# A change to a kernel

A Trainium2 kernel in Tile. Each change is traced through the code before it is run; then its result is given, and at the end why.

## The inputs

From the reference program:

~~~python
D_MODEL = 1024
BATCH = 1
SEQ = 4096
DEPTH = 1
MIX_WIDTH = D_MODEL
CONV_WIDTH = MIX_WIDTH // 2
ATTN_HEADS = 8
HEAD_DIM = (MIX_WIDTH - CONV_WIDTH) // ATTN_HEADS
ATTN_WIDTH = ATTN_HEADS * HEAD_DIM
CONV_K = 3
DILATED_CONFIGS = ((128, 1), (512, 4), (2048, 16))
Q_BLOCK = 128
NUM_BUCKETS = 32
MAX_DISTANCE = 1024
EPS = 1e-6
NEG = -1e30
kernel_name = "hybrid_shortconv_dilated_attn_block"
_drawn_inputs = setup_inputs
def setup_inputs(seed: int = 0) -> dict:
    key = jax.random.key(seed)
    ks = jax.random.split(key, 9)
    proj_cols = 4 * CONV_WIDTH + 4 * ATTN_WIDTH
    x = jax.random.normal(ks[0], (BATCH, SEQ, D_MODEL), jnp.float32)
    norm_w = 1.0 + 0.05 * jax.random.normal(ks[1], (D_MODEL,), jnp.float32)
    w_in = jax.random.normal(ks[2], (D_MODEL, proj_cols), jnp.float32) * D_MODEL ** -0.5
    conv_w = jax.random.normal(ks[3], (CONV_K, CONV_WIDTH), jnp.float32) * CONV_K ** -0.5
    conv_b = 0.01 * jax.random.normal(ks[4], (CONV_WIDTH,), jnp.float32)
    q_norm_w = 1.0 + 0.05 * jax.random.normal(ks[5], (HEAD_DIM,), jnp.float32)
    k_norm_w = 1.0 + 0.05 * jax.random.normal(ks[6], (HEAD_DIM,), jnp.float32)
    rel_bias = 0.5 * jax.random.normal(ks[7], (NUM_BUCKETS, ATTN_HEADS), jnp.float32)
    w_out = jax.random.normal(ks[8], (MIX_WIDTH, D_MODEL), jnp.float32) * MIX_WIDTH ** -0.5
    return {"x": x, "norm_w": norm_w, "w_in": w_in, "conv_w": conv_w, "conv_b": conv_b,
            "q_norm_w": q_norm_w, "k_norm_w": k_norm_w, "rel_bias": rel_bias, "w_out": w_out}
def setup_inputs(seed=0):
    import zlib
    import numpy as np
    out = dict(_drawn_inputs(seed))
    spreads = {}
    factors = {'conv_b': 8.0, 'q_norm_w': 8.0, 'k_norm_w': 8.0, 'rel_bias': 3.227}
    for name, (base, spread) in spreads.items():
        noise = np.random.default_rng([zlib.crc32(name.encode()), seed]).standard_normal(out[name].shape)
        drawn = base * np.exp(spread * noise) if base else spread * noise
        out[name] = __import__('jax').numpy.asarray(drawn.astype(out[name].dtype))
    for name, factor in factors.items():
        out[name] = (out[name] * factor).astype(out[name].dtype)
    return out
~~~

## The kernel

This version passes the check below. Parts that the changes do not touch are left out, as marked.

~~~python
import math
from contextlib import ExitStack
import concourse.bass as bass
import concourse.tile as tile
from concourse import mybir
from concourse._compat import with_exitstack
import concourse._compat as _compat
def _warn_once_fixed(msg, *args, **kwargs):
    kwargs.pop("level", None)
_compat.warn_once_per_call_stack = _warn_once_fixed
_compat.log.warn_once_per_call_stack = _warn_once_fixed
F32 = mybir.dt.float32
F32R = mybir.dt.float32r
F16 = mybir.dt.float16
I32 = mybir.dt.int32
AF = mybir.ActivationFunctionType
OP = mybir.AluOpType
AX = mybir.AxisListType
PSUM = bass.MemoryType.PSUM
DRAM = bass.MemoryType.DRAM
S = 4096
D = 1024
WC = 4 * D
H = 8
DH = 64
KT = D // 128
NT = S // 128
DILS = (1, 4, 16)
HALF = 64
NBK = 32
EPS = 1e-6
RW = 2 * (DH + 2)
P_SCALE = 16384.0
V_SCALE = 1024.0
QK_SCALE = 1024.0
BIG = 3.0e38
VEC = 383
def dap(t, off, dims):
    return bass.AP(tensor=t.tensor, offset=t.offset + off, ap=[list(d) for d in dims])
@with_exitstack
def tile_hybrid_block(
    ctx: ExitStack,
    tc: tile.TileContext,
    x: bass.AP,
    norm_w: bass.AP,
    w_in: bass.AP,
    conv_w: bass.AP,
    conv_b: bass.AP,
    q_norm_w: bass.AP,
    k_norm_w: bass.AP,
    rel_bias: bass.AP,
    w_out: bass.AP,
    onehot: bass.AP,
    out: bass.AP,
):
    nc = tc.nc
    ctx.enter_context(tc.manual_schedule())
    xf = x.rearrange("b s d -> (b s) d")
    of = out.rearrange("b s d -> (b s) d")
    dram = ctx.enter_context(tc.tile_pool(name="dram", bufs=1, space=DRAM))
    hT_d = [dram.tile([128, KT, 256], F32, name=f"hT{c}") for c in range(16)]
    qs_d = dram.tile([H, 128, S], F16, name="qs_d")
    ks_d = dram.tile([H, 128, S], F16, name="ks_d")
    v_d = dram.tile([S, H, 128], F16, name="v_d")
# ... lines 65 to 74 stand in the diff
    cvec = consts.tile([128, DH], F32, name="cvec")
    cw = consts.tile([128, 4, 4], F32, name="cw")
    wh = [wpool.tile([128, 512], F32R, name=f"wh{i}") for i in range(16)]
    wl = [wpool.tile([128, 512], F32R, name=f"wl{i}") for i in range(16)]
    hbh = [wpool.tile([128, KT, 256], F32R, name=f"hbh{i}") for i in range(2)]
    hbl = [wpool.tile([128, KT, 256], F32R, name=f"hbl{i}") for i in range(2)]
    def split(hi, lo, src, hi_eng, lo_eng):
        if hi_eng is nc.scalar:
            nc.scalar.activation(hi, src, AF.Copy)
        else:
# ... lines 85 to 91 stand in the diff
        got = {}
        def dma(n):
            got[n] = stage_in(pieces[n][2])
# ... lines 95 to 114 stand in the diff
        for i in range(8 * g, 8 * g + 8):
            kt, j = i // 2, i % 2
            src = w_out[kt * 128:(kt + 1) * 128, j * 512:(j + 1) * 512]
# ... lines 118 to 123 stand in the diff
    wl2 = [pa.tile([128, 512], F32R, name=f"wl2_{i}") for i in range(16)]
    vinv = pa.tile([128, 512], F32, name="vinv")
    mhalf = pa.tile([128, H], F32, name="mhalf")
    nc.vector.memset(mhalf, -0.5)
    XT = {}
    def load_x(t):
        XT[t] = pa.tile([128, D], F32, name="xt", bufs=2)
        nc.sync.dma_start(XT[t], xf[t * 128:(t + 1) * 128, :])
    load_x(0)
    nwc = pa.tile([128, KT], F32, name="nwc")
    nc.sync.dma_start(nwc, dap(norm_w, 0, [[1, 128], [128, KT]]))
# ... lines 135 to 141 stand in the diff
    ones = pa.tile([128, 128], F32R, name="ones")
    nc.vector.tensor_scalar(ones, jp, 0.0, 1.0, op0=OP.mult, op1=OP.add)
    def w_in_piece(cg, kt):
# ... lines 145 to 170 stand in the diff
        for g in range(2):
            p = ps.tile([128, 4, 128], F32, name=f"pxt{g}")
# ... lines 173 to 179 stand in the diff
            nc.gpsimd.tensor_tensor(lo[:, s], h32, hi[:, s].bitcast(F32), op=OP.subtract)
            nc.sync.dma_start(hT_d[t // 2][:, s, half], h32)
        HT[t] = (hi, lo)
    def mm(ts, j, hi_w, lo_w):
        out = [ps.tile([128, 512], F32, name=f"pd{(j + n) % 4}") for n in range(len(ts))]
        for kt in range(KT):
            for p, t in zip(out, ts):
                hi, lo = HT[t]
                nc.tensor.matmul(p, hi[:, kt, :], hi_w[kt], start=kt == 0, stop=False)
                nc.tensor.matmul(p, hi[:, kt, :], lo_w[kt], start=False, stop=False)
# ... lines 190 to 207 stand in the diff
    def stacks(t, which):
        p = ps.tile([128, H, 128], F16, name="pst", bufs=2)
        q16 = Q16.pop((t, which))
        for h in range(H):
            nc.tensor.transpose(p[:, h, :], q16[:, h, :], ident16)
        e = pa.tile([128, H, 128], F16, name="ste", bufs=2)
        nc.scalar.activation(e, p, AF.Copy)
        dst = qs_d if which == "q" else ks_d
        nc.sync.dma_start(dap(dst, t * 128, [[S, 128], [128 * S, H], [1, 128]]), e)
    def post_v(t, p):
        v16 = pa.tile([128, H, 128], F16, name="h16v")
        pv = p.rearrange("p (h d) -> p h d", h=H)
        nc.scalar.activation(v16[:, :, 0:DH], pv, AF.Copy)
        nc.vector.tensor_tensor(v16[:, :, DH:128], pv, v16[:, :, 0:DH], op=OP.subtract)
        nc.sync.dma_start(v_d[t * 128:(t + 1) * 128], v16)
    def post_z(t, p):
        th = pa.tile([128, 512], F32, name="wk", bufs=3)
        nc.scalar.activation(th, p, AF.Tanh, scale=0.5)
        sz = pa.tile([128, 512], F32, name="sz")
# ... lines 227 to 336 stand in the diff
        nc.sync.dma_start(cw[:, :, j], dap(conv_w, j * 512, [[1, 128], [128, 4]]))
    nc.sync.dma_start(cw[:, :, 3], dap(conv_b, 0, [[1, 128], [128, 4]]))
    nc.vector.tensor_scalar(cw, cw, 0.5, None, op0=OP.mult)
    HP = {}
    def load_h(n, g):
        if n < 32:
            h32 = pb.tile([128, 2, 256], F32, name="hb32", bufs=2)
            nc.sync.dma_start(h32, hT_d[n % 16][:, 2 * g:2 * g + 2])
            HP[n, g] = h32
    def split_h(n, g):
        if n < 32:
            s = slice(2 * g, 2 * g + 2)
            split(hbh[n % 2][:, s], hbl[n % 2][:, s], HP.pop((n, g)), nc.vector, nc.gpsimd)
    MB, GB = {}, {}
    bg = []
    todo = []
    def conv_tail(c, cg, m, gt):
        w = 257 if c == 15 else 256
        cc = pb.tile([128, 257], F32, name="cc")
        cy = pb.tile([128, 257], F32, name="cy", bufs=2)
        k = cw[:, cg, :]
        a = 1 if c == 0 else 0
        t0 = c * 256 - 1
        def f0():
            nc.vector.tensor_scalar(cc[:, :w], m[:, 0:w], k[:, 0:1], k[:, 3:4], op0=OP.mult, op1=OP.add)
        def f1():
            nc.vector.scalar_tensor_tensor(cc[:, :w], m[:, 1:1 + w], k[:, 1:2], cc[:, :w], op0=OP.mult, op1=OP.add)
        def f2():
            nc.vector.scalar_tensor_tensor(cc[:, :w], m[:, 2:2 + w], k[:, 2:3], cc[:, :w], op0=OP.mult, op1=OP.add)
            nc.gpsimd.tensor_tensor(cy[:, :w], cc[:, :w], gt[:, :w], op=OP.mult)
# ... lines 367 to 375 stand in the diff
            for g in range(2):
                cg = 2 * sweep + g
                m = pb.tile([128, 259], F32, name=f"mb{g}", bufs=2)
                gt = pb.tile([128, 257], F32, name=f"gb{g}", bufs=2)
                if c == 0:
                    nc.vector.memset(m[:, 0:2], 0.0)
                    nc.vector.memset(gt[:, 0:1], 0.0)
                else:
                    nc.vector.tensor_copy(m[:, 0:2], MB[g][:, 256:258])
                    nc.vector.tensor_copy(gt[:, 0:1], GB[g][:, 256:257])
                if c == 15:
                    nc.vector.memset(m[:, 258:259], 0.0)
                MB[g], GB[g] = m, gt
                cu = cs = None
                for e, j in enumerate((0, 2, 3, 1)):
                    p = ps.tile([128, 256], F32, name="pc", bufs=3)
                    for kt in range(KT):
                        wj = slice(j * 128, j * 128 + 128)
                        w_h, w_l = wh[g * 8 + kt][:, wj], wl[g * 8 + kt][:, wj]
                        nc.tensor.matmul(p, w_h, hi[:, kt, :], start=kt == 0, stop=False)
                        nc.tensor.matmul(p, w_h, lo[:, kt, :], start=False, stop=False)
                        nc.tensor.matmul(p, w_l, hi[:, kt, :], start=False, stop=kt == KT - 1)
                        if kt < KT - 1:
                            yield
                    if j == 0:
                        cu = pb.tile([128, 256], F32, name="cu")
                        nc.scalar.activation(cu, p, AF.Copy)
                    elif j == 2:
                        nc.vector.tensor_tensor(m[:, 2:258], p, cu, op=OP.mult)
                    elif j == 3:
                        ct = pb.tile([128, 256], F32, name="ct")
                        nc.scalar.activation(ct, p, AF.Tanh, scale=0.5)
                        cs = pb.tile([128, 256], F32, name="cs")
                        nc.vector.scalar_tensor_tensor(cs, ct, 1.0, p, op0=OP.add, op1=OP.mult)
                    else:
                        nc.vector.tensor_tensor(gt[:, 1:257], p, cs, op=OP.mult)
                        todo.extend(conv_tail(c, cg, m, gt))
                    if g == 0:
                        split_h(n + 1, e)
                        load_h(n + 1 + (e + 2) // 4, (e + 2) % 4)
                    yield
                if c == 15:
                    bg.extend(conv_w_tasks(1, g) if sweep == 0 else w_out_tasks(g))
    dense = conv_gen()
    state = dict(done=False, owed=0.0)
    def fill(n):
        state["owed"] += n
        while state["owed"] >= 1.0 and not state["done"]:
            state["owed"] -= 1.0
            if bg:
                bg.pop(0)()
            if todo:
                todo.pop(0)()
            try:
                next(dense)
            except StopIteration:
                state["done"] = True
    qs = [pb.tile([128, S], F16, name=f"qs{i}") for i in range(2)]
    ks = [pb.tile([128, S], F16, name=f"ks{i}") for i in range(2)]
    kx = [pb.tile([128, S], F16, name=f"kx{i}") for i in range(2)]
    bt = pb.tile([128, 3, 2, 256], F32, name="bt")
    def load_bias(pr, g):
        for i in range(2):
            nc.sync.dma_start(bt[:, g, i, :], dap(bv_d, ((2 * pr + i) * 3 + g) * 128 * VEC + 127, [[VEC - 1, 128], [1, 256]]))
    def load_stacks(pr, a, b):
        c = slice(a, b)
        for i in range(2):
            h = 2 * pr + i
            nc.sync.dma_start(qs[i][:, c], qs_d[h, :, c])
            nc.sync.dma_start(ks[i][:, c], ks_d[h, :, c])
            nc.sync.dma_start(kx[i][0:64, c], ks_d[h, 64:128, c])
            nc.sync.dma_start(kx[i][64:128, c], ks_d[h, 0:64, c])
    VR = H * 128
    def v_rows(pr, tok, dims):
        return dap(v_d, tok * VR + pr * 256, dims)
    def load_v(pr, g, grp):
        d = DILS[g]
        vt = pb.tile([128, 12, 256], F16, name="vt", bufs=2)
        if d == 16:
            r = grp * 4
            nc.sync.dma_start(vt[0:64, 0:4, :], v_rows(pr, r, [[16 * VR, 64], [VR, 4], [1, 256]]))
            nc.sync.dma_start(vt[:, 4:8, :], v_rows(pr, 16 * 64 + r, [[16 * VR, 128], [VR, 4], [1, 256]]))
            nc.sync.dma_start(vt[0:64, 8:12, :], v_rows(pr, 16 * 192 + r, [[16 * VR, 64], [VR, 4], [1, 256]]))
        elif d == 4:
            r = grp
            nc.sync.dma_start(vt[0:64, 0, :], v_rows(pr, r, [[4 * VR, 64], [1, 256]]))
            nc.sync.dma_start(vt[:, 1:8, :], v_rows(pr, 4 * 64 + r, [[4 * VR, 128], [512 * VR, 7], [1, 256]]))
            nc.sync.dma_start(vt[0:64, 8, :], v_rows(pr, 4 * 960 + r, [[4 * VR, 64], [1, 256]]))
        else:
            lo = 1 if grp == 0 else 0
            hi = 8 if grp == 3 else 9
            nc.sync.dma_start(vt[:, lo:hi, :], v_rows(pr, 128 * (8 * grp + lo) - 64, [[VR, 128], [128 * VR, hi - lo], [1, 256]]))
            if grp == 0:
                nc.sync.dma_start(vt[0:64, 0, :], v_rows(pr, 0, [[VR, 64], [1, 256]]))
            if grp == 3:
                nc.sync.dma_start(vt[0:64, 8, :], v_rows(pr, S - 64, [[VR, 64], [1, 256]]))
        return vt
    groups = [(pr, g, grp) for pr in range(4) for g in (0, 2, 1) for grp in range(4)]
    units = []
    for gi, (pr, g, grp) in enumerate(groups):
        d = DILS[g]
        for b in range(8):
            if d == 16:
                r, n, nb = grp * 4 + b // 2, b % 2, 2
                vidx = (b // 2 + 4 * n, b // 2 + 4 * n + 4)
            elif d == 4:
                r, n, nb, vidx = grp, b, 8, (b, b + 1)
            else:
                r, n, nb, vidx = 0, 8 * grp + b, 32, (b, b + 1)
            first, last = n == 0, n == nb - 1
            units.append(dict(pr=pr, g=g, d=d, grp=grp, gi=gi, b=b, r=r, q0=128 * n,
                              k0=128 * n - (0 if first else 64), kn=256 - 64 * first - 64 * last,
                              b0=64 if first else 0, vidx=vidx,
                              parts=[(0, 64 if first else 128), (64 if first else 128, 64 if last else 128)]))
    VT, OT, ST = {}, {}, {}
    def cols(d, r, a, n):
        return slice(r + d * a, r + d * (a + n - 1) + 1, d)
    def qk(u):
        U = units[u]
        if U["b"] == 0:
            OT[U["gi"]] = pb.tile([128, 8, 2, DH + 2], F32, name="ot", bufs=2)
        ot = OT[U["gi"]]
        p = ps.tile([128, 2, 256], F32, name="pS", bufs=2)
        L = pb.tile([128, 2, 256], F32, name="L", bufs=3)
        kn, b = U["kn"], U["b"]
        qc, kc = cols(U["d"], U["r"], U["q0"], 128), cols(U["d"], U["r"], U["k0"], kn)
        for i in range(2):
            nc.tensor.matmul(p[:, i, 0:kn], qs[i][:, qc], ks[i][:, kc], start=True, stop=False)
            nc.tensor.matmul(p[:, i, 0:kn], qs[i][:, qc], kx[i][:, kc], start=False, stop=True)
        for i in range(2):
            nc.vector.tensor_tensor_reduce(
                out=L[:, i, 0:kn], in0=p[:, i, 0:kn], in1=bt[:, U["g"], i, U["b0"]:U["b0"] + kn],
                scale=alpha, scalar=BIG, op0=OP.add, op1=OP.min, accum_out=ot[:, b, i, DH:DH + 1])
        for i in range(2):
            nc.scalar.activation(L[:, i, 0:kn], L[:, i, 0:kn], AF.Exp, scale=-1.0,
                                 bias=ot[:, b, i, DH:DH + 1], accum_out=ot[:, b, i, DH + 1:DH + 2])
        ST[u] = L
    def tr(u):
        U = units[u]
        L = ST[u]
        p = ps.tile([128, 2, 2, 128], F32, name="pT", bufs=2)
        hi = pb.tile([128, 2, 2, 128], F16, name="ph", bufs=2)
        lo = pb.tile([128, 2, 2, 128], F16, name="pl", bufs=2)
        for j, (c0, rows) in enumerate(U["parts"]):
            for i in range(2):
                nc.tensor.transpose(p[0:rows, j, i, :], L[:, i, c0:c0 + rows], identf)
        rr = [r for _, r in U["parts"]]
        pieces = [(128, slice(0, 2))] if rr == [128, 128] else [(rr[0], slice(0, 1)), (rr[1], slice(1, 2))]
        for rows, j in pieces:
            nc.scalar.activation(hi[0:rows, j], p[0:rows, j], AF.Copy, scale=P_SCALE)
        for rows, j in pieces:
            nc.vector.scalar_tensor_tensor(lo[0:rows, j], p[0:rows, j], P_SCALE, hi[0:rows, j],
                                           op0=OP.mult, op1=OP.subtract)
        ST[u] = (hi, lo)
    def av(u):
        U = units[u]
        hi, lo = ST.pop(u)
        vt = VT[U["gi"]]
        p = ps.tile([128, 2, DH], F32, name="pO")
        for i in range(2):
            seq = []
            for j, (_, rows) in enumerate(U["parts"]):
                v = vt[0:rows, U["vidx"][j], i * 128:i * 128 + 128]
                seq += [(hi[0:rows, j, i, :], v[:, 0:DH]), (hi[0:rows, j, i, :], v[:, DH:128]),
                        (lo[0:rows, j, i, :], v[:, 0:DH])]
            for n, (a, v) in enumerate(seq):
                nc.tensor.matmul(p[:, i, :], a, v, start=n == 0, stop=n == len(seq) - 1)
        ot = OT[U["gi"]]
        nc.scalar.activation(ot[:, U["b"], :, 0:DH], p, AF.Copy)
        if U["b"] == 7:
            g, grp, d = U["g"], U["grp"], U["d"]
            base, R = U["pr"] * RW, 4 * RW
            src = ot.rearrange("p b i e -> p b (i e)")
            if d == 16:
                for n in range(2):
                    dst = dap(o_d[g], (2048 * n + 4 * grp) * R + base, [[16 * R, 128], [R, 4], [1, RW]])
                    nc.sync.dma_start(dst, src[:, n:8:2, :])
            elif d == 4:
                nc.sync.dma_start(dap(o_d[g], grp * R + base, [[4 * R, 128], [512 * R, 8], [1, RW]]), src)
            else:
                nc.sync.dma_start(dap(o_d[g], 1024 * grp * R + base, [[R, 128], [128 * R, 8], [1, RW]]), src)
# ... lines 557 to 566 stand in the diff
    fill(start)
    qk(0)
    qk(1)
    for u in range(NU):
        U = units[u]
        if U["b"] == 0 and U["gi"] + 1 < len(groups):
            VT[U["gi"] + 1] = load_v(*groups[U["gi"] + 1])
        if u + 2 < NU:
            qk(u + 2)
        fill(per / 3)
        tr(u)
        fill(per / 3)
        if u > 0:
            av(u - 1)
        fill(per / 3)
        if state["done"]:
            for _ in range(4):
# ... lines 584 to 589 stand in the diff
                load_stacks(pr + 1, a, a + 1024)
                if U["b"] == 5:
                    load_stacks(pr + 1, 3072, S)
                    load_bias(pr + 1, 1)
            if U["grp"] == 0 and U["b"] == 0:
                load_bias(pr + 1, 0)
                load_bias(pr + 1, 2)
    av(NU - 1)
    while not state["done"]:
        fill(1)
    run_tasks(todo)
    run_tasks(bg)
    phB.close()
    pc = ctx.enter_context(tc.tile_pool(name="pc", bufs=1))
    ps = ctx.enter_context(tc.tile_pool(name="psC", bufs=1, space=PSUM))
    CL, Y, PR = {}, {}, {}
    def c_load(t):
        ot = pc.tile([128, 3, H, DH + 2], F32, name="co", bufs=4)
        r = slice(t * 128, (t + 1) * 128)
        yc = pc.tile([128, 4, 128], F32, name="cyc", bufs=4)
        nc.sync.dma_start(yc, dap(y_d, t * 128, [[S, 128], [128 * S, 4], [1, 128]]))
        for g in range(3):
            nc.sync.dma_start(ot[:, g].rearrange("p h e -> p (h e)"), o_d[g][r].rearrange("p a e -> p (a e)"))
        sz = pc.tile([128, 512], F32, name="csz", bufs=4)
        nc.sync.dma_start(sz, sz_d[r])
        xr = pc.tile([128, D], F32, name="cxr", bufs=4)
        nc.sync.dma_start(xr, xf[r])
        CL[t] = (ot, sz, yc, xr)
    def conv_part(t):
        yc = CL[t][2]
        hi = pc.tile([128, KT, 128], F32R, name="yh", bufs=3)
        lo = pc.tile([128, KT, 128], F32R, name="yl", bufs=3)
        split(hi[:, 0:4], lo[:, 0:4], yc, nc.scalar, nc.gpsimd)
        Y[t] = [hi, lo, None]
    def join(t):
        ot, sz, _, _ = CL[t]
        nm, dn = ot[:, :, :, DH], ot[:, :, :, DH + 1]
        mn = pc.tile([128, H], F32, name="jm", bufs=2)
        nc.vector.tensor_tensor(mn, nm[:, 0], nm[:, 1], op=OP.min)
        nc.vector.tensor_tensor(mn, mn, nm[:, 2], op=OP.min)
        w = pc.tile([128, 3, H], F32, name="jw", bufs=2)
        nc.vector.tensor_tensor(w, mn[:, None, :].to_broadcast([128, 3, H]), nm, op=OP.subtract)
        nc.scalar.activation(w, w, AF.Exp)
        dd = pc.tile([128, 3, H], F32, name="jd", bufs=2)
        nc.vector.tensor_tensor(dd, w, dn, op=OP.mult)
        den = pc.tile([128, H], F32, name="js", bufs=2)
        nc.vector.tensor_tensor(den, dd[:, 0], dd[:, 1], op=OP.add)
        nc.vector.tensor_tensor(den, den, dd[:, 2], op=OP.add)
        nc.vector.reciprocal(mn, den)
        nc.vector.tensor_tensor(w, w, mn[:, None, :].to_broadcast([128, 3, H]), op=OP.mult)
        a = []
        for g in range(3):
            ag = pc.tile([128, H, DH], F32, name=f"ja{g}", bufs=2)
            eng = nc.gpsimd if g == 2 else nc.vector
            eng.tensor_tensor(ag, ot[:, g, :, 0:DH], w[:, g, :, None].to_broadcast([128, H, DH]), op=OP.mult)
            a.append(ag)
        nc.vector.tensor_tensor(a[0], a[0], a[1], op=OP.add)
        nc.vector.tensor_tensor(a[0], a[0], a[2], op=OP.add)
        nc.vector.tensor_tensor(a[0], a[0], sz.rearrange("p (h e) -> p h e", h=H), op=OP.mult)
        Y[t][2] = a[0].rearrange("p h e -> p (h e)")
    def y_transpose(t):
        hi, lo, ya = Y[t]
        p = ps.tile([128, 4, 128], F32, name="py", bufs=2)
        for j in range(4):
            nc.tensor.transpose(p[:, j, :], ya[:, j * 128:(j + 1) * 128], identf)
        split(hi[:, 4:8], lo[:, 4:8], p, nc.scalar, nc.vector)
    def project(t, half):
        hi, lo, _ = Y[t]
        for j in range(2):
            if half == 0:
                PR[t, j] = ps.tile([128, 512], F32, name="pr", bufs=6)
            p = PR[t, j]
            for kt in range(4 * half, 4 * half + 4):
                w_h, w_l = wh[2 * kt + j], wl[2 * kt + j]
                nc.tensor.matmul(p, hi[:, kt, :], w_h, start=kt == 0, stop=False)
                nc.tensor.matmul(p, hi[:, kt, :], w_l, start=False, stop=False)
                nc.tensor.matmul(p, lo[:, kt, :], w_h, start=False, stop=kt == KT - 1)
        if half == 1:
            xr = CL.pop(t)[3]
            res = pc.tile([128, D], F32, name="res", bufs=2)
            for j in range(2):
                c = slice(j * 512, (j + 1) * 512)
                nc.vector.tensor_tensor(res[:, c], PR.pop((t, j)), xr[:, c], op=OP.add)
            nc.sync.dma_start(of[t * 128:(t + 1) * 128, :], res)
            Y.pop(t)
# ... lines 675 to 683 left out
    for t in range(NT):
        if t + 3 < NT:
            c_load(t + 3)
        if t + 2 < NT:
            conv_part(t + 2)
        if t >= 1 and t + 1 < NT:
            project(t + 1, 0)
        project(t, 1)
        if t + 1 < NT:
            y_transpose(t + 1)
        if t + 2 < NT:
            join(t + 2)
def _onehot():
    import numpy as np
    a = np.zeros((NBK + 1, 3, VEC), np.float32)
    hb, me = NBK // 2, NBK // 4
    for g, d in enumerate(DILS):
        for u in range(VEC):
            j = u - 191
            if abs(j) > HALF:
                a[NBK, g, u] = 1e30
# ... lines 705 to 709 left out
_INS = ['x', 'norm_w', 'w_in', 'conv_w', 'conv_b', 'q_norm_w', 'k_norm_w', 'rel_bias', 'w_out']
_OUTS = [((1, 4096, 1024), 'float32')]
def kernel(**inputs):
# ... lines 713 to 719 left out
    named = [(n, _np.ascontiguousarray(inputs[n])) for n in _INS] + [("onehot", _onehot())]
    for name, a in named:
        arrays[f"in_{name}_dram"] = a
        args.append(nc.dram_tensor(f"in_{name}_dram", a.shape, _mybir.dt.from_np(a.dtype), kind="ExternalInput").ap())
    for i, (shape, dtype) in enumerate(_OUTS):
        dt = _mybir.dt.from_np(_np.dtype(dtype))
        args.append(nc.dram_tensor(f"out_{i}_dram", shape, dt, kind="ExternalOutput").ap())
# ... lines 727 to 729 left out
    got = tuple(r.results[0][f"out_{i}_dram"] for i in range(len(_OUTS)))
    return got[0]
~~~

## The check

Each version is built for the chip and then run in the instruction-level simulator with its race detector on. The run must end, and the outputs must be finite and agree with the reference within bounds. A version can fail by a data race, a semaphore race, a deadlock, NaN or inf, wrong values, a read of memory that it has not written, or a refusal by the build. The simulator fills memory that was never written with NaN and refuses most reads of bytes that still belong to an earlier tile. Tile gives a tile its slot at its first write; tiles of one tag take their slots in the order in which the code first writes them, while other ready work may be reordered; a deadlock over slots is found when the kernel is built.

## Change 1, to the kernel above

~~~diff
--- before.py
+++ after.py
@@ -65,10 +65,11 @@
     sz_d = dram.tile([S, 512], F32, name="sz_d")
     y_d = dram.tile([4, 128, S], F32, name="y_d")
     o_d = [dram.tile([S, 4, RW], F32, name=f"o_d{g}") for g in range(3)]
+    vec_d = dram.tile([H, 3, VEC], F32, name="vec_d")
     bv_d = dram.tile([H, 3, 128, VEC], F32, name="bv_d")
     consts = ctx.enter_context(tc.tile_pool(name="consts", bufs=1))
     wpool = ctx.enter_context(tc.tile_pool(name="wpool", bufs=1))
-    stage = ctx.enter_context(tc.tile_pool(name="stage", bufs=3))
+    stage = [None]
     identf = consts.tile([128, 128], F32, name="identf")
     ident16 = consts.tile([128, 128], F16, name="ident16")
     alpha = consts.tile([128, 1], F32, name="alpha")
@@ -85,7 +86,7 @@
             hi_eng.tensor_copy(hi, src)
         lo_eng.tensor_tensor(lo, src, hi.bitcast(F32), op=OP.subtract)
     def stage_in(src):
-        st = stage.tile([128, 512], F32, name="wst")
+        st = stage[0].tile([128, 512], F32, name="wst")
         nc.sync.dma_start(st if len(src.ap) == 2 else st.rearrange("p (a b) -> p a b", a=src.ap[1][1]), src)
         return st
     def w_tasks(pieces):
@@ -95,20 +96,20 @@
         def spl(n):
             hi, lo, _, he, le = pieces[n]
             split(hi, lo, got.pop(n), he, le)
-        tasks = [lambda: dma(0), lambda: dma(1)]
+        tasks = [lambda n=n: dma(n) for n in range(3)]
         for n in range(len(pieces)):
             tasks.append(lambda n=n: spl(n))
-            if n + 2 < len(pieces):
-                tasks.append(lambda n=n: dma(n + 2))
+            if n + 3 < len(pieces):
+                tasks.append(lambda n=n: dma(n + 3))
         return tasks
-    def run_tasks(tasks):
-        for f in tasks:
-            f()
+    def run_tasks(tasks, n=None):
+        for _ in range(len(tasks) if n is None else min(n, len(tasks))):
+            tasks.pop(0)()
     def conv_w_tasks(sweep, g):
         pieces = []
         for kt in range(KT):
             src = dap(w_in, kt * 128 * WC + (2 * sweep + g) * 128, [[WC, 128], [512, 4], [1, 128]])
-            pieces.append((wh[g * 8 + kt], wl[g * 8 + kt], src, nc.scalar, nc.gpsimd))
+            pieces.append((wh[g * 8 + kt], wl[g * 8 + kt], src, nc.scalar, nc.gpsimd if kt % 2 else nc.vector))
         return w_tasks(pieces)
     def w_out_tasks(g):
         pieces = []
@@ -118,6 +119,7 @@
             pieces.append((wh[i], wl[i], src, nc.scalar, nc.gpsimd if i % 2 else nc.vector))
         return w_tasks(pieces)
     phA = ExitStack()
+    stage[0] = phA.enter_context(tc.tile_pool(name="stageA", bufs=4))
     pa = phA.enter_context(tc.tile_pool(name="pa", bufs=1))
     ps = phA.enter_context(tc.tile_pool(name="psA", bufs=1, space=PSUM))
     wh2 = [pa.tile([128, 512], F32R, name=f"wh2_{i}") for i in range(16)]
@@ -135,7 +137,7 @@
     cq = pa.tile([128, 3, DH], F32, name="cq")
     nc.sync.dma_start(cq[:, 0, :], dap(q_norm_w, 0, [[0, 128], [1, DH]]))
     nc.sync.dma_start(cq[:, 1, :], dap(k_norm_w, 0, [[0, 128], [1, DH]]))
-    jp = pa.tile([128, 128], I32, name="jp")
+    jp = pa.tile([128, 128], I32, name="wk", bufs=3)
     nc.gpsimd.iota(jp, pattern=[[1, 128]], base=0, channel_multiplier=-1)
     nc.vector.tensor_scalar(identf, jp, 0.0, None, op0=OP.is_equal)
     nc.vector.tensor_copy(ident16, identf)
@@ -145,26 +147,29 @@
         return w_in[kt * 128:(kt + 1) * 128, cg * 512:(cg + 1) * 512]
     def w_in_tasks(cg, hi, lo):
         return w_tasks([(hi[kt], lo[kt], w_in_piece(cg, kt), nc.scalar, nc.vector) for kt in range(KT)])
-    def rsqrt(ss, n, scale, mul, tag):
-        ms = pa.tile([128, n], F32, name="rs_m" + tag, bufs=2)
-        r0 = pa.tile([128, n], F32, name="rs_r" + tag, bufs=2)
-        tt = pa.tile([128, n], F32, name="rs_t" + tag, bufs=2)
+    def rsqrt1(ss, n, scale, tag):
+        ms = pa.tile([128, n], F32, name="rs_m" + tag, bufs=4)
+        r0 = pa.tile([128, n], F32, name="rs_r" + tag, bufs=4)
         nc.vector.tensor_scalar(ms, ss, scale, EPS, op0=OP.mult, op1=OP.add)
         nc.gpsimd.tensor_tensor(r0, ms, mhalf[:, :n], op=OP.pow)
+        return ms, r0
+    def rsqrt2(rs, mul):
+        ms, r0 = rs
+        tt = pa.tile(ms.shape, F32, name=f"rs_t{ms.shape[1]}", bufs=2)
         nc.vector.tensor_tensor(tt, r0, r0, op=OP.mult)
         nc.vector.tensor_tensor(tt, tt, ms, op=OP.mult)
         nc.vector.tensor_scalar(tt, tt, -0.5 * mul, 1.5 * mul, op0=OP.mult, op1=OP.add)
         nc.vector.tensor_tensor(r0, r0, tt, op=OP.mult)
         return r0
-    XN, HT = {}, {}
-    def stats(t):
-        xn = XT[t]
+    HT = {}
+    RX = {}
+    def stats1(t):
         sq = pa.tile([128, D], F16, name="xsq")
         ss = pa.tile([128, 1], F32, name="ssx", bufs=2)
-        nc.scalar.activation(sq, xn, AF.Square, accum_out=ss)
-        r = rsqrt(ss, 1, 1.0 / D, 1.0, "x")
-        nc.vector.tensor_scalar(xn, xn, r, None, op0=OP.mult)
-        XN[t] = xn
+        nc.scalar.activation(sq, XT[t], AF.Square, accum_out=ss)
+        RX[t] = rsqrt1(ss, 1, 1.0 / D, "x")
+    def stats2(t):
+        nc.vector.tensor_scalar(XT[t], XT[t], rsqrt2(RX.pop(t), 1.0), None, op0=OP.mult)
     def x_transpose(t):
         half = slice((t % 2) * 128, (t % 2) * 128 + 128)
         hi, lo = hbh[(t // 2) % 2][:, :, half], hbl[(t // 2) % 2][:, :, half]
@@ -173,7 +178,7 @@
             h32 = pa.tile([128, 4, 128], F32, name="h32", bufs=3)
             for k in range(4):
                 kt = 4 * g + k
-                nc.tensor.transpose(p[:, k, :], XN[t][:, kt * 128:(kt + 1) * 128], identf)
+                nc.tensor.transpose(p[:, k, :], XT[t][:, kt * 128:(kt + 1) * 128], identf)
             s = slice(4 * g, 4 * g + 4)
             nc.vector.tensor_tensor(h32, p, nwc[:, s, None].to_broadcast([128, 4, 128]), op=OP.mult)
             nc.scalar.activation(hi[:, s], h32, AF.Copy)
@@ -190,18 +195,22 @@
                 nc.tensor.matmul(p, lo[:, kt, :], hi_w[kt], start=False, stop=kt == KT - 1)
         return out
     Q16 = {}
-    def post_qk(t, which, p):
+    PQ = {}
+    def post_qk1(t, which, p):
         sq = pa.tile([128, 512], F32, name="wk", bufs=3)
         nc.scalar.activation(sq, p, AF.Square)
         ss = pa.tile([128, H], F32, name="ssq", bufs=2)
         nc.vector.tensor_reduce(ss, sq.rearrange("p (h d) -> p h d", h=H), axis=AX.X, op=OP.add)
-        r = rsqrt(ss, H, 1.0 / DH, 1.0 if which == "q" else QK_SCALE, "q")
+        PQ[t, which] = (p, rsqrt1(ss, H, 1.0 / DH, "q"))
+    def post_qk2(t, which):
+        p, rs = PQ.pop((t, which))
+        r = rsqrt2(rs, 1.0 if which == "q" else QK_SCALE)
         qn = pa.tile([128, H, DH], F32, name="wk", bufs=3)
         nc.vector.tensor_tensor(qn, p.rearrange("p (h d) -> p h d", h=H),
                                 r[:, :, None].to_broadcast([128, H, DH]), op=OP.mult)
         if which == "q":
             nc.vector.tensor_tensor(qn, qn, cvec[:, None, :].to_broadcast([128, H, DH]), op=OP.mult)
-        q16 = pa.tile([128, H, 128], F16, name="h16" + which, bufs=2 if which == "q" else 1)
+        q16 = pa.tile([128, H, 128], F16, name="h16" + which)
         nc.scalar.activation(q16[:, :, 0:DH], qn, AF.Copy)
         nc.vector.tensor_tensor(q16[:, :, DH:128], qn, q16[:, :, 0:DH], op=OP.subtract)
         Q16[t, which] = q16
@@ -227,110 +236,205 @@
         nc.vector.scalar_tensor_tensor(sz, th, 1.0, p, op0=OP.add, op1=OP.mult)
         nc.gpsimd.tensor_tensor(sz, sz, vinv, op=OP.mult)
         nc.sync.dma_start(sz_d[t * 128:(t + 1) * 128], sz)
-    def v_scale():
-        pcs = ps.tile([128, 512], F32, name="pxt0")
-        for kt in range(KT):
-            st = stage_in(w_in_piece(6, kt))
-            nc.scalar.activation(wh2[kt], st, AF.Abs, scale=nwc[:, kt:kt + 1])
-            nc.tensor.matmul(pcs, ones, wh2[kt], start=kt == 0, stop=kt == KT - 1)
-        vs = pa.tile([128, 512], F32, name="sz")
-        nc.vector.tensor_scalar(vinv, pcs, 1e-30, None, op0=OP.max)
-        nc.vector.reciprocal(vs, vinv)
-        nc.vector.tensor_scalar(vs, vs, V_SCALE, None, op0=OP.mult)
-        nc.vector.tensor_scalar(vinv, vinv, 0.5 / (V_SCALE * P_SCALE), None, op0=OP.mult)
-        return vs
-    def load_wv(vs):
-        for kt in range(KT):
-            st = stage_in(w_in_piece(6, kt))
-            nc.vector.tensor_tensor(st, st, vs, op=OP.mult)
-            split(wh2[kt], wl2[kt], st, nc.scalar, nc.vector)
-    def bias_rows():
-        rb = pa.tile([NBK + 1, H], F32, name="rb")
-        nc.vector.memset(rb, 1.0)
-        nc.sync.dma_start(rb[0:NBK, :], rel_bias)
-        ria = pa.tile([128, 1], F32, name="ria")
-        nc.vector.reciprocal(ria, alpha)
-        for g in range(3):
-            oh = pa.tile([128, 512], F32, name="wk", bufs=3)
-            bv = pa.tile([128, 512], F32, name="sz")
-            nc.sync.dma_start(oh[0:NBK + 1, 0:VEC], onehot[:, g, :])
-            p = ps.tile([128, 512], F32, name="pxt0")
-            nc.tensor.matmul(p[0:H, 0:VEC], rb, oh[0:NBK + 1, 0:VEC], start=True, stop=True)
-            nc.vector.tensor_scalar(bv[0:H, 0:VEC], p[0:H, 0:VEC], ria[0:H, :], BIG, op0=OP.mult, op1=OP.min)
-            nc.sync.dma_start(dap(bv_d, g * 128 * VEC, [[3 * 128 * VEC, H], [VEC, 128], [1, VEC]]),
-                              bv[0:H, None, 0:VEC].to_broadcast([H, 128, VEC]))
+    VS = {}
+    def v_scale_tasks():
+        pcs = ps.tile([128, 512], F32, name="pst", bufs=2)
+        got = {}
+        def dma(n):
+            got[n] = stage_in(w_in_piece(6, n))
+        def add(n):
+            nc.scalar.activation(wh2[n], got.pop(n), AF.Abs, scale=nwc[:, n:n + 1])
+        def fin():
+            for n in range(KT):
+                nc.tensor.matmul(pcs, ones, wh2[n], start=n == 0, stop=n == KT - 1)
+            vs = pa.tile([128, 512], F32, name="sz")
+            nc.vector.tensor_scalar(vinv, pcs, 1e-30, None, op0=OP.max)
+            nc.vector.reciprocal(vs, vinv)
+            nc.vector.tensor_scalar(vs, vs, V_SCALE, None, op0=OP.mult)
+            nc.vector.tensor_scalar(vinv, vinv, 0.5 / (V_SCALE * P_SCALE), None, op0=OP.mult)
+            VS[0] = vs
+        tasks = [lambda n=n: dma(n) for n in range(3)]
+        for n in range(KT):
+            tasks.append(lambda n=n: add(n))
+            if n + 3 < KT:
+                tasks.append(lambda n=n: dma(n + 3))
+        return tasks + [fin]
+    def w_v_tasks():
+        got = {}
+        def dma(n):
+            got[n] = stage_in(w_in_piece(6, n))
+        def spl(n):
+            st = got.pop(n)
+            nc.vector.tensor_tensor(st, st, VS[0], op=OP.mult)
+            split(wh2[n], wl2[n], st, nc.scalar, nc.vector)
+        tasks = [lambda n=n: dma(n) for n in range(3)]
+        for n in range(KT):
+            tasks.append(lambda n=n: spl(n))
+            if n + 3 < KT:
+                tasks.append(lambda n=n: dma(n + 3))
+        return tasks
+    rb = pa.tile([NBK + 1, H], F32, name="rb")
+    ria = pa.tile([128, 1], F32, name="ria")
+    def bias_rows(g):
+        if g == 0:
+            nc.vector.memset(rb, 1.0)
+            nc.sync.dma_start(rb[0:NBK, :], rel_bias)
+            nc.vector.reciprocal(ria, alpha)
+        oh = pa.tile([128, 512], F32, name="wk", bufs=3)
+        bv = pa.tile([128, 512], F32, name="sz")
+        nc.sync.dma_start(oh[0:NBK + 1, 0:VEC], onehot[:, g, :])
+        p = ps.tile([128, 512], F32, name="pxt0")
+        nc.tensor.matmul(p[0:H, 0:VEC], rb, oh[0:NBK + 1, 0:VEC], start=True, stop=True)
+        nc.vector.tensor_scalar(bv[0:H, 0:VEC], p[0:H, 0:VEC], ria[0:H, :], BIG, op0=OP.mult, op1=OP.min)
+        nc.sync.dma_start(vec_d[:, g, :], bv[0:H, 0:VEC])
+    def bias_copies(g):
+        nc.sync.dma_start(dap(bv_d, g * 128 * VEC, [[3 * 128 * VEC, H], [VEC, 128], [1, VEC]]),
+                          dap(vec_d, g * VEC, [[3 * VEC, H], [0, 128], [1, VEC]]))
     def first_chunk():
         for g in range(4):
             st = stage_in(hT_d[0][:, 2 * g:2 * g + 2])
             s = slice(2 * g, 2 * g + 2)
             split(hbh[0][:, s], hbl[0][:, s], st.rearrange("p (k a) -> p k a", k=2), nc.scalar, nc.vector)
-    stats(0)
+    def gains():
+        nc.vector.scalar_tensor_tensor(cq[:, 2, :], cq[:, 0, :], -0.125, cq[:, 1, :], op0=OP.mult, op1=OP.mult)
+        cab = pa.tile([128, DH], F32, name="cab")
+        nc.vector.scalar_tensor_tensor(cab, cq[:, 2, :], -1.0, cq[:, 2, :], op0=OP.mult, op1=OP.max)
+        cm = pa.tile([128, 2], F32, name="cm")
+        nc.vector.tensor_reduce(cm[:, 0:1], cab, axis=AX.X, op=OP.max)
+        nc.vector.tensor_scalar(cm[:, 0:1], cm[:, 0:1], 1e-30, None, op0=OP.max)
+        nc.vector.tensor_scalar(alpha, cm[:, 0:1], 1.0 / (QK_SCALE * QK_SCALE), None, op0=OP.mult)
+        nc.vector.reciprocal(cm[:, 1:2], cm[:, 0:1])
+        nc.vector.tensor_scalar(cvec, cq[:, 2, :], cm[:, 1:2], QK_SCALE, op0=OP.mult, op1=OP.mult)
+    WQ, WK, WV, WZ = (wh[0:8], wl[0:8]), (wh[8:16], wl[8:16]), (wh2[0:8], wl2[0:8]), (wh2[8:16], wl2[8:16])
     load_x(1)
-    run_tasks(w_in_tasks(4, wh[0:8], wl[0:8]))
+    tq = w_in_tasks(4, *WQ)
+    run_tasks(tq, 3)
+    stats1(0)
+    stats2(0)
     x_transpose(0)
-    stats(1)
+    run_tasks(tq, 2)
+    stats1(1)
+    run_tasks(tq, 2)
+    stats2(1)
     x_transpose(1)
-    nc.vector.scalar_tensor_tensor(cq[:, 2, :], cq[:, 0, :], -0.125, cq[:, 1, :], op0=OP.mult, op1=OP.mult)
-    cab = pa.tile([128, DH], F32, name="cab")
-    nc.vector.scalar_tensor_tensor(cab, cq[:, 2, :], -1.0, cq[:, 2, :], op0=OP.mult, op1=OP.max)
-    cm = pa.tile([128, 2], F32, name="cm")
-    nc.vector.tensor_reduce(cm[:, 0:1], cab, axis=AX.X, op=OP.max)
-    nc.vector.tensor_scalar(cm[:, 0:1], cm[:, 0:1], 1e-30, None, op0=OP.max)
-    nc.vector.tensor_scalar(alpha, cm[:, 0:1], 1.0 / (QK_SCALE * QK_SCALE), None, op0=OP.mult)
-    nc.vector.reciprocal(cm[:, 1:2], cm[:, 0:1])
-    nc.vector.tensor_scalar(cvec, cq[:, 2, :], cm[:, 1:2], QK_SCALE, op0=OP.mult, op1=OP.mult)
-    run_tasks(w_in_tasks(5, wh[8:16], wl[8:16]))
-    pq = mm((0, 1), 0, wh[0:8], wl[0:8])
-    vs = v_scale()
-    pk = mm((0, 1), 2, wh[8:16], wl[8:16])
-    run_tasks(w_in_tasks(7, wh2[8:16], wl2[8:16]))
+    run_tasks(tq)
     load_x(2)
-    for t in range(2):
-        post_qk(t, "q", pq[t])
-        post_qk(t, "k", pk[t])
-    load_wv(vs)
-    pz = mm((0, 1), 0, wh2[8:16], wl2[8:16])
+    load_x(3)
+    pq = mm((0, 1), 0, *WQ)
+    gains()
+    run_tasks(w_in_tasks(5, *WK))
+    pk = mm((0, 1), 2, *WK)
+    tz = w_in_tasks(7, *WZ)
+    run_tasks(tz, 3)
+    post_qk1(0, "q", pq[0])
+    post_qk1(1, "q", pq[1])
+    run_tasks(tz, 4)
+    post_qk2(0, "q")
+    run_tasks(tz, 2)
     stacks(0, "q")
+    post_qk2(1, "q")
+    run_tasks(tz, 2)
+    pz = mm((0, 1), 0, *WZ)
+    run_tasks(tz)
+    tv = v_scale_tasks()
+    run_tasks(tv, 3)
+    post_qk1(0, "k", pk[0])
+    post_qk1(1, "k", pk[1])
+    stats1(2)
+    stats1(3)
+    post_qk2(0, "k")
+    stacks(1, "q")
+    stats2(2)
+    x_transpose(2)
+    run_tasks(tv, 4)
     stacks(0, "k")
-    load_x(3)
-    stats(2)
-    x_transpose(2)
+    post_qk2(1, "k")
+    stats2(3)
+    x_transpose(3)
+    run_tasks(tv, 4)
     for t in range(2):
         post_z(t, pz[t])
-    pv = mm((0, 1), 2, wh2[0:8], wl2[0:8])
-    stacks(1, "q")
     stacks(1, "k")
-    stats(3)
+    pq = mm((2, 3), 2, *WQ)
+    run_tasks(tv)
+    tv = w_v_tasks()
+    run_tasks(tv, 3)
+    post_qk1(2, "q", pq[0])
+    post_qk1(3, "q", pq[1])
+    pk = mm((2, 3), 0, *WK)
+    run_tasks(tv, 4)
+    post_qk2(2, "q")
+    run_tasks(tv, 4)
+    pz = mm((2, 3), 2, *WZ)
+    stacks(2, "q")
+    post_qk2(3, "q")
+    run_tasks(tv, 4)
+    post_qk1(2, "k", pk[0])
+    post_qk1(3, "k", pk[1])
+    post_qk2(2, "k")
+    run_tasks(tv)
+    load_x(4)
+    load_x(5)
+    pv = mm((0, 1), 0, *WV)
+    stacks(3, "q")
+    stacks(2, "k")
+    post_qk2(3, "k")
+    for t in range(2):
+        post_z(t + 2, pz[t])
+    stats1(4)
+    stats2(4)
+    x_transpose(4)
+    pv2 = mm((2, 3), 2, *WV)
+    stacks(3, "k")
     for t in range(2):
         post_v(t, pv[t])
-    pq = mm((2,), 0, wh[0:8], wl[0:8])[0]
-    for t in range(2, NT):
-        post_qk(t, "q", pq)
+    stats1(5)
+    stats2(5)
+    pq = mm((4,), 0, *WQ)[0]
+    for t in range(2):
+        post_v(t + 2, pv2[t])
+    tw = []
+    for t in range(4, NT):
+        if t == NT - 1:
+            tw = conv_w_tasks(0, 0)
+            run_tasks(tw, 3)
+        post_qk1(t, "q", pq)
         if t + 1 < NT:
             x_transpose(t + 1)
         if t + 2 < NT:
             load_x(t + 2)
-        pk = mm((t,), 1, wh[8:16], wl[8:16])[0]
-        post_qk(t, "k", pk)
-        pv = mm((t,), 2, wh2[0:8], wl2[0:8])[0]
+        post_qk2(t, "q")
+        run_tasks(tw, 6)
+        pk = mm((t,), 1, *WK)[0]
+        post_qk1(t, "k", pk)
+        run_tasks(tw, 6)
+        pv = mm((t,), 2, *WV)[0]
         stacks(t, "q")
+        post_qk2(t, "k")
+        if t == NT - 1:
+            run_tasks(tw)
+            tw = conv_w_tasks(0, 1)
+            run_tasks(tw, 9)
         post_v(t, pv)
         if t + 2 < NT:
-            stats(t + 2)
-        if t == NT - 1:
-            run_tasks(conv_w_tasks(0, 0))
-        pz = mm((t,), 3, wh2[8:16], wl2[8:16])[0]
+            stats1(t + 2)
+        pz = mm((t,), 3, *WZ)[0]
+        run_tasks(tw)
         post_z(t, pz)
+        if t + 2 < NT:
+            stats2(t + 2)
         if t + 1 < NT:
-            pq = mm((t + 1,), 0, wh[0:8], wl[0:8])[0]
+            pq = mm((t + 1,), 0, *WQ)[0]
         stacks(t, "k")
-        if t == 4:
-            bias_rows()
+        if 6 <= t < 9:
+            bias_rows(t - 6)
+        if 9 <= t < 12:
+            bias_copies(t - 9)
         if t == NT - 2:
             first_chunk()
-    run_tasks(conv_w_tasks(0, 1))
     phA.close()
     phB = ExitStack()
+    stage[0] = phB.enter_context(tc.tile_pool(name="stageB", bufs=3))
     pb = phB.enter_context(tc.tile_pool(name="pb", bufs=1))
     ps = phB.enter_context(tc.tile_pool(name="psB", bufs=1, space=PSUM))
     for j in range(3):
@@ -367,9 +471,9 @@
         def f3():
             nc.sync.dma_start(y_d[cg, :, t0 + a:t0 + w], cy[:, a:w])
         return [f0, f1, f2, f3]
+    load_h(1, 0)
+    load_h(1, 1)
     def conv_gen():
-        load_h(1, 0)
-        load_h(1, 1)
         for n in range(32):
             sweep, c = divmod(n, 16)
             hi, lo = hbh[n % 2], hbl[n % 2]
@@ -557,10 +661,6 @@
     load_stacks(0, 0, 1024)
     load_bias(0, 0)
     VT[0] = load_v(*groups[0])
-    for a in range(1024, S, 1024):
-        load_stacks(0, a, a + 1024)
-    load_bias(0, 2)
-    load_bias(0, 1)
     NU = len(units)
     start, tail = 32, 14
     per = (2048 - start) / (NU - tail)
@@ -584,6 +684,12 @@
                 if bg:
                     bg.pop(0)()
         pr = U["pr"]
+        if pr == 0 and U["g"] == 0 and U["grp"] == 0:
+            if 1 <= U["b"] < 4:
+                load_stacks(0, 1024 * U["b"], 1024 * U["b"] + 1024)
+            if U["b"] == 4:
+                load_bias(0, 2)
+                load_bias(0, 1)
         if pr < 3 and U["g"] == 1:
             if U["grp"] == 3 and U["b"] in (1, 3, 5):
                 a = {1: 0, 3: 1024, 5: 2048}[U["b"]]
~~~

### Trace

**1. The diff by hunk.**
- `vec_d` is added in DRAM. `stage` becomes a list holding `stageA` (bufs=4) and later `stageB` (bufs=3).
- `w_tasks` fetches three pieces ahead. `run_tasks(tasks, n)` pops tasks, all of them or the first n. Some `lo` subtractions of the conv pieces move to the vector engine.
- `jp` joins tag `wk` (3 slots).
- `rsqrt`, `stats` and `post_qk` are each cut in two. `h16q` drops from 2 slots to 1, and `rs_m`/`rs_r` rise to 4.
- `v_scale_tasks` takes its PSUM from tag `pst` and defers `vinv` and `VS[0]` to `fin`. `w_v_tasks` replaces `load_wv`.
- `bias_rows(g)` writes `vec_d`, and `bias_copies(g)` expands it into `bv_d`.
- The opening runs tiles 0 to 3 in pairs through `pd0..pd3`, with `WQ, WK, WV, WZ` naming the weights. The loop starts at t=4.
- Phase B loads its first chunk and its stacks at other places.

**2. PSUM space in phase A.** `pxt0` and `pxt1` take 2 banks, `pd0..pd3` take 4, and `pst` with bufs=2 takes 2, [128,8,128] F16 being 2048 B. The total is 8. `pcs` is [128,512] F32, also 2048 B, so it fits its tag. In SBUF, `stageA` adds one 2 KiB slot while `h16q` gives back 2 KiB and `jp` 512 B. The remaining growth is small tiles.

**3. Length of a task list.** With KT=8, `w_tasks` gives 3 dma, then spl0 dma3, spl1 dma4, spl2 dma5, spl3 dma6, spl4 dma7, spl5, spl6, spl7. That is 3 + 8 + 5 = 16. `v_scale_tasks` has the same shape plus `fin`, 17 in all.

**4. WQ and WK.** `tq` runs 3, 2, 2, then `run_tasks(tq)` with no count, before `pq = mm((0, 1), 0, *WQ)`. All eight pieces are written. `run_tasks(w_in_tasks(5, *WK))` is complete before `pk`. Both are sound.

**5. WZ.** Are all eight pieces of `WZ` written before the first product that reads them? The calls before `pz = mm((0, 1), 0, *WZ)` are `run_tasks(tz, 3)`, `(tz, 4)`, `(tz, 2)` and `(tz, 2)`, 11 tasks.
- First 3: dma0, dma1, dma2.
- Next 4: spl0, dma3, spl1, dma4.
- Next 2: spl2, dma5.
- Next 2: spl3, dma6.

Left in the list are spl4, dma7, spl5, spl6 and spl7. The bare `run_tasks(tz)` stands on the line after `pz = mm(...)`.

`mm` loops `for kt in range(KT)` and reads `hi_w[kt]` and `lo_w[kt]` up to kt=7. Trips kt=0..3 read wh2[8..11] and wl2[8..11], written by spl0..spl3. Trip kt=4 reads wh2[12] and wl2[12], and kt=7 reads wh2[15] and wl2[15].

Does anything else write wh2[12..15] earlier? `add(n)` writes only `wh2[n]` for n<8, and later at that. `w_v_tasks` writes 0..7. The two families are allocated in `pa` and have no earlier writer. The matmul is traced before the write, so a dependency tracked in program order makes the later split wait for the matmul, not the reverse. This is a read of bytes never written, on every schedule.

**6. vinv.** `post_z(t, pz[t])` for t=0,1 executes `nc.gpsimd.tensor_tensor(sz, sz, vinv, op=OP.mult)`. `vinv` is written only inside `fin`. The calls on `tv` before that loop are 3, 4 and 4, again 11 of 17. `fin` is the 17th and runs at the bare `run_tasks(tv)`, after `stacks(1, "k")` and `pq = mm((2, 3), 2, *WQ)`. `vinv` has no other writer, `memset` being given to `mhalf` only. A second read before any write, also certain, further on than step 5.

**7. WV.** `w_v_tasks` runs 3, 4, 4, 4 and then the rest before `pv = mm((0, 1), 0, *WV)`. `VS[0]` is set by `fin` before the first `spl`. The tile `vs` has tag `sz`, one slot. `post_z(2)` first writes `sz` after the last `spl`, so that slot is released in time.

**8. Could the build stop on PSUM slots first?** `pz = mm((2, 3), 2, *WZ)` writes `pd3` before `post_qk2(3, "q")` reads the older `pd3`. The tensor engine then waits for the vector read. That read is the first multiply, into `qn`, ahead of the write to `q16` which needs `stacks(2, "q")`. Nothing before it on the vector queue needs a later tensor instruction: `post_qk2(2, "q")` and the splits use finished data, and `wk` has a slot free from `sq(2)`. No cycle appears.

The same shape occurs with `pv` on `pd1` and `post_qk2(3, "k")`. There too the read comes before the dependence on `h16k`, and `stacks(2, "k")` follows only on the tensor queue.

**9. One-slot tags.** `h16q`: post_qk2(0), stacks(0), post_qk2(1), stacks(1), then 2, 3 and the loop alternate. `h16k` alternates likewise. `xt` with 2 slots: `load_x(2)` and `load_x(3)` come after both first transposes, `load_x(4)` and `load_x(5)` after `x_transpose(3)`, and `load_x(6)` at t=4 after `x_transpose(4)`. `wst` with 4 slots never holds more than 3 pending.

**10. hbh halves.** `x_transpose(4)` overwrites hbh[0] after `pv` has consumed tiles 0 and 1. `x_transpose(6)` at t=5 overwrites hbh[1] after `pv2`. `first_chunk` at t=30 writes hbh[0] while tiles 30 and 31 use hbh[1].

**11. Bias and phase B.** `bias_rows(0..2)` run at t=6..8 and `bias_copies(0..2)` at t=9..11, so `vec_d` is written before it is read. The source step of 0 in `bias_copies` is on the reading side, and the Trainium skill's DMA page allows a source to repeat. In phase B the g=0 groups of pair 0 come first. With d=1, `load_stacks` for 1024..4096 is issued at b=1..3 of group 0, and unit u+2 first needs column 1024 at b=5, through `qk(7)`, whose k0+kn reaches 1088. `load_bias(0, 2)` at b=4 precedes the g=2 units.

**12. Weighing.** Two reads without any earlier write are certain: wh2/wl2[12..15] in the first `pz`, and `vinv` in the first `post_z`. The matmul at kt=4 is met first. NaN fill would spread from it if the read were let through, and a builder that gives slots at first write could complain instead, but the cause is the unwritten read. The forecast is a failure as a read of memory never written.

Verdict before the run: it reads memory that it has not written, or goes out of bounds (chance of passing: 3 in 100).

### Result

The version read memory that it had not written, or went out of bounds.

~~~text
RuntimeError: Attempt to read data for sbuf tensor wh2_12_153 (id: 59) accessed memory that's uninitialized
~~~

## Trying a fix

Steps 5 and 6 found it. The message's `wh2_12` is the first tile that `pz = mm((0, 1), 0, *WZ)` reads after only 11 of 16 `tz` tasks. Step 6's `vinv` is the same slip. Moving `fin` up alone would keep `vs` in the one `sz` slot that `post_z` needs before the splits free it.

~~~diff
--- before.py
+++ after.py
@@ -248,10 +248,6 @@
             for n in range(KT):
                 nc.tensor.matmul(pcs, ones, wh2[n], start=n == 0, stop=n == KT - 1)
-            vs = pa.tile([128, 512], F32, name="sz")
             nc.vector.tensor_scalar(vinv, pcs, 1e-30, None, op0=OP.max)
-            nc.vector.reciprocal(vs, vinv)
-            nc.vector.tensor_scalar(vs, vs, V_SCALE, None, op0=OP.mult)
             nc.vector.tensor_scalar(vinv, vinv, 0.5 / (V_SCALE * P_SCALE), None, op0=OP.mult)
-            VS[0] = vs
         tasks = [lambda n=n: dma(n) for n in range(3)]
         for n in range(KT):
@@ -265,4 +261,9 @@
             got[n] = stage_in(w_in_piece(6, n))
         def spl(n):
+            if n == 0:
+                vs = pa.tile([128, 512], F32, name="sz")
+                nc.vector.reciprocal(vs, vinv)
+                nc.vector.tensor_scalar(vs, vs, 0.5 / P_SCALE, None, op0=OP.mult)
+                VS[0] = vs
             st = got.pop(n)
             nc.vector.tensor_tensor(st, st, VS[0], op=OP.mult)
@@ -334,7 +335,6 @@
     stacks(0, "q")
     post_qk2(1, "q")
-    run_tasks(tz, 2)
+    run_tasks(tz)
     pz = mm((0, 1), 0, *WZ)
-    run_tasks(tz)
     tv = v_scale_tasks()
     run_tasks(tv, 3)
@@ -352,10 +352,9 @@
     stats2(3)
     x_transpose(3)
-    run_tasks(tv, 4)
+    run_tasks(tv)
     for t in range(2):
         post_z(t, pz[t])
     stacks(1, "k")
     pq = mm((2, 3), 2, *WQ)
-    run_tasks(tv)
     tv = w_v_tasks()
     run_tasks(tv, 3)
~~~

All `WZ` pieces now precede `pz`, and `vinv` precedes both `post_z` calls. `vs` takes `sz` after them and leaves it before tile 2's. The rescaling is by powers of two: the reciprocal of c * 0.5 / (V_SCALE * P_SCALE), times 0.5 / P_SCALE, is V_SCALE / c. No tile is added. The remaining risk is a hidden slot cycle where `pd3` and `pd1` are reused before their last read in code order; step 8 argues against the cycle. Chance of passing: 80 in 100.

The patched version passed the check.

The pass confirms that both early reads are gone and that computing `vs` from `vinv`, after the two `post_z` calls, closes no slot cycle. It settles nothing about a chip. The patch cures the fault and keeps the paired opening and the counted task lists. One phrase is loose: "the first tile that `pz = mm((0, 1), 0, *WZ)` reads" is wh2[8]. wh2[12] is the first unwritten one.

## Why change 1 failed

The rule is Tile's, which records each access as the code is traced: Python trace order decides which write a read can wait for, so a product traced before a split gives Tile no earlier write to wait on. The original kernel ran all of `run_tasks(w_in_tasks(7, wh2[8:16], wl2[8:16]))` before its `pz`, and `v_scale()` whole before `post_z`.

On a chip the code would multiply by whatever SBUF holds in wh2[12..15] and wl2[12..15], spoiling z for tiles 0 and 1.

The trace in hindsight. The forecast was right, and steps 5 and 6 decided it. One clause of step 6 is false, "`memset` being given to `mhalf` only": `rb`, `m` and `gt` are also memset. `vinv` still has no writer outside `fin`. No run shows that second fault's message, since the first one ended the run and the patch removed both.

The failing version's build finished, so it had no slot deadlock, which settles step 8 and the deadlock side of step 9. The failing run left the rest of steps 9 to 11 untested. The patched version keeps those lines and passed, which bears them out in the simulator.

To carry over. When a preload that ran whole becomes a task list drained in counted pieces, add up the counts before each consumer and compare the last index written with the last index that the consumer's loop reads. Do the same for values set only by a closing task such as `fin`, and before moving such a task up, check which one-slot tags its tiles would hold.
